# A change to a kernel

A Trainium2 kernel in raw Bass. Each change is traced through the code before it is run; then its result is given, and at the end why.

## The inputs

From the reference program:

~~~python
D_MODEL = 1024
BATCH = 1
SEQ = 512
DEPTH = 2
N_AB_LAYERS = (DEPTH + 1) // 2
N_C_LAYERS = DEPTH // 2
M_HEADS = 4
M_QK_DIM = 64
M_V_DIM = 128
M_CHUNK = 64
GATE_SOFTCAP = 15.0
G_HEADS = 4
G_K_DIM = 128
G_V_DIM = 128
G_CHUNK = 64
SHORT_CONV = 4
C_HEADS = 8
C_K_DIM = D_MODEL // C_HEADS
C_V_DIM = D_MODEL // C_HEADS
C_CHUNK = 32
D_FF = 2816
FFN_CONV = 3
EPS = 1e-6
M_QK = M_HEADS * M_QK_DIM
M_V = M_HEADS * M_V_DIM
G_QK = G_HEADS * G_K_DIM
G_V = G_HEADS * G_V_DIM
AB_SPLITS = (M_QK, M_QK, M_V, M_V, M_HEADS, M_HEADS, G_QK, G_QK, G_V, G_V, G_HEADS, G_HEADS)
AB_SPLIT_IDX = tuple(int(s) for s in np.cumsum(AB_SPLITS)[:-1])
AB_IN = sum(AB_SPLITS)
AB_MIX = M_V + G_V
C_K_TOTAL = C_HEADS * C_K_DIM
C_MIX = C_HEADS * C_V_DIM
C_IN = 2 * C_K_TOTAL + 2 * C_MIX
DEPTH_2 = 1
CHUNK = 64
HEAD_DIM = 64
POOL_WINDOWS = (2, 4, 8, 16)
POOL_WIDTH = D_MODEL // 4
POOL_GROUP = POOL_WIDTH // len(POOL_WINDOWS)
DSA_WIDTH = 3 * D_MODEL // 8
FOX_WIDTH = 3 * D_MODEL // 8
def setup_inputs(seed=0):
    out = dict(first_inputs(seed))
    for name, value in second_inputs(seed + 1).items():
        if name != "x":
            out[name + "_2"] = value
    return out
def setup_inputs(seed=0):
    import zlib
    import numpy as np
    out = dict(_drawn_inputs(seed))
    spreads = {}
    factors = {'norm_g_2': 8.0, 'pool_scale_2': 4.994, 'fox_bf_2': 3.394, 'final_g_2': 2.8}
    for name, (base, spread) in spreads.items():
        noise = np.random.default_rng([zlib.crc32(name.encode()), seed]).standard_normal(out[name].shape)
        drawn = base * np.exp(spread * noise) if base else spread * noise
        out[name] = __import__('jax').numpy.asarray(drawn.astype(out[name].dtype))
    for name, factor in factors.items():
        out[name] = (out[name] * factor).astype(out[name].dtype)
    return out
~~~

## The kernel

This version passes the check below. Parts that the changes do not touch are left out, as marked.

~~~python
from contextlib import ExitStack
import numpy as np
import concourse.bass as bass
from concourse import mybir
from concourse.alu_op_type import AluOpType as ALU
F32 = mybir.dt.float32
F32R = mybir.dt.float32r
U32 = mybir.dt.uint32
ACT = mybir.ActivationFunctionType
AX = mybir.AxisListType.X
P = 128
T = 512
NT = T // P
D = 1024
KD = D // P
# ... lines 16 to 20 left out
_CST = [("ident", P), ("ones", P), ("upper", P), ("causal", P), ("chunkdiag", P), ("levels", P * len(LEVELS)),
# ... lines 22 to 37 left out
class Chain:
    def __init__(self, eng, sem):
        self.eng, self.sem, self.base, self.n = eng, sem, 0, 0
    def link(self, ins):
        self.n += 1
        ins.then_inc(self.sem, 1)
        self.eng.wait_ge(self.sem, self.base + self.n)
    def loop(self, per_step, i):
        self.base, self.enter, self.n = self.base + self.n + i * per_step, (self.base + self.n, per_step), 0
    def end(self, steps):
        before, per_step = self.enter
        assert self.n == per_step, (self.n, per_step)
        self.base, self.n = before + per_step * steps, 0
# ... lines 51 to 55 left out
class Core:
    def __init__(self, nc, a):
# ... lines 58 to 63 left out
        self.ws = [(sb(f"w{s}_high", [P, D], F32R), sb(f"w{s}_low", [P, D], F32R)) for s in range(4)]
        self.y = sb("y_mix", [P, KD, T], F32)
        self.w = sb("w_ring", [P, 4, D], F32)
        self.sq = sb("sq", [P, 2, T], F32)
        self.rstd = sb("rstd", [P, T], F32)
        self.cst = sb("cst_sb", [P, NCST], F32)
        self.col = sb("col_sb", [P, NCOL], F32)
        self.epsc = sb("eps_col", [P, 1], F32)
# ... lines 72 to 79 left out
        self.ps = [nc.alloc_psum_tensor(f"bank{i}", [P, T], F32) for i in range(8)]
    def sb(self, name, shape, dtype=F32):
        return self.stack.enter_context(self.nc.sbuf_tensor(name, shape, dtype))
# ... lines 83 to 87 left out
    def load_ahead(self, sp, tiles, first=0, upto=0):
        for s, tile in enumerate(tiles):
# ... lines 90 to 93 left out
    def first_loads(self, sp, tiles, first=0):
# ... lines 95 to 127 left out
    def project(self, out, j, ready=None, first=0, last=KD):
        for m in range(first, last):
            if ready:
                ready(m)
            s = slice(m * P, (m + 1) * P)
            ins = self.product(out, [x[:, s] for x in self.ws[j]], [x[:, m, :] for x in (self.uh, self.ul)], m == 0, m == KD - 1)
        return ins
    def turn(self, out, x):
        for c in range(NT):
            s = slice(c * P, (c + 1) * P)
# ... lines 138 to 144 left out
    def here(self):
        return list(self.loads), self.base, self.products
    def go(self, state):
        loads, self.base, self.products = state
        self.loads = list(loads)
    def c(self, name, lo=0, hi=None):
        at, w = CST[name]
        return self.cst[:, at + lo:at + (w if hi is None else hi)]
# ... lines 153 to 155 left out
class Opening:
    def __init__(self, k, tag, gain, slots, turns, tile, product, extra=0):
        self.k, self.gain, self.slots, self.turns, self.tile, self.product, self.extra = k, gain, slots, turns, tile, product, extra
        self.u_high, self.u_low, self.squared, self.gathered, self.summed, self.chained, self.rooted = (
            k.sem(f"{s}_{tag}") for s in ("u_high", "u_low", "x_squared", "x_gathered", "x_summed", "x_chained", "x_rooted"))
    def high(self, act, m, lo=0, hi=T):
        k = self.k
        k.nc.scalar.activation(k.uh[:, m, lo:hi], k.x[:, m, lo:hi], ACT.Copy, scale=self.gain(m)).then_inc(self.u_high, 1)
    def low(self, dve, m):
        k = self.k
        dve.wait_ge(self.u_high, m + 1 + self.extra)
        k.nc.vector.scalar_tensor_tensor(k.ul[:, m, :], k.x[:, m, :], self.gain(m), k.uh[:, m, :].bitcast(F32), ALU.mult, ALU.subtract).then_inc(self.u_low, 1)
    def square(self, act, m, out):
        k = self.k
        k.nc.scalar.activation(out, k.x[:, m, :], ACT.Square).then_inc(self.squared, 1)
    def gather(self, dve, square):
        k = self.k
        for m in range(1, KD):
            dve.wait_ge(self.squared, m + 1)
            if m > 1:
                dve.wait_ge(self.gathered, m - 1)
            k.nc.vector.tensor_tensor(k.rn[:, :], square(0) if m == 1 else k.rn[:, :], square(m), ALU.add).then_inc(self.gathered, 1)
    def root(self, act):
        k = self.k
        act.wait_ge(self.summed, 1)
        Chain(act, self.chained).link(k.nc.scalar.activation(k.rn[:, :], k.ps[4][:, :], ACT.Ln, bias=k.epsc[:, 0:1], scale=1.0 / D))
        k.nc.scalar.activation(k.rn[:, :], k.rn[:, :], ACT.Exp, scale=-0.5).then_inc(self.rooted, 1)
    def one(self, pe, j, m):
        k, s = self.k, self.slots[j]
        c = slice(m * P, (m + 1) * P)
        return k.product(k.ps[s][:, :], [x[:, c] for x in k.ws[s]], [x[:, m, :] for x in (k.uh, k.ul)], m == 0, m == KD - 1)
    def project(self, pe, groups, ones=None):
# ... lines 188 to 205 left out
        for j in range(4):
# ... lines 207 to 211 left out
            if j == 1:
                if ones:
                    pe.wait_ge(ones, 16)
                pe.wait_ge(self.gathered, KD - 1)
                k.nc.tensor.matmul(k.ps[4][:, :], k.c("ones"), k.rn[:, :], start=True, stop=True).then_inc(self.summed, 1)
# ... lines 217 to 223 left out
def load_inputs(k, gain, gate, ahead):
# ... lines 225 to 227 left out
    op = Opening(k, "ab_in", gain, (3, 0, 1, 2), (0, 0, 0, 0), 0, 0)
# ... lines 229 to 232 left out
    with nc.Block() as block:
# ... lines 234 to 259 left out
        def _(act):
            nc.scalar.preload_act_table_set(LNEXP)
            act.wait_ge(gains_loaded, 16)
            for m in range(KD):
# ... lines 264 to 272 left out
                if m % 2:
                    op.square(act, m - 1, k.y[:, m - 1, :])
                    op.square(act, m, k.y[:, m, :])
            act.wait_ge(maxed, 2)
            nc.scalar.activation(t[:, 1:3, :], t[:, 1:3, :], ACT.Exp).then_inc(powered, 1)
# ... lines 278 to 284 left out
        def _(dve):
            nc.vector.memset(k.epsc[:, :], EPS).then_inc(eps_set, 1)
# ... lines 287 to 297 left out
            ch = Chain(dve, maxed)
# ... lines 299 to 302 left out
            ch2 = Chain(dve, bounded)
# ... lines 304 to 312 left out
class KTiles:
# ... lines 314 to 326 left out
        ins = k.product(k.ps[m][:, :], [x[:, m * P:(m + 1) * P] for x in k.ws[2 + s]], [x[:, :] for x in self.sp2[s]], start, stop)
# ... lines 328 to 333 left out
    def multiply(self, pe, free):
        k, last = self.k, self.tiles - 2
# ... lines 336 to 347 left out
        self.wait_tile(pe, last)
        for m in range(KD // 2):
            self.product(pe, 0, m, False, False)
        self.wait_tile(pe, last + 1)
# ... lines 352 to 356 left out
    def src(self, act, n, s=None):
        s = n if s is None else s
        self.k.nc.scalar.activation(self.sp2[s][0][:, :], self.src_tiles[:, bass.ds(n, 1), :].rearrange("p a t -> p (a t)"), ACT.Copy).then_inc(self.src_high, 1)
    def rest(self, dve, n, s=None):
        s = n if s is None else s
# ... lines 362 to 380 left out
class Halves:
    def __init__(self, k, tag, weights, order, heads, ahead=(), own=()):
        self.k, self.weights, self.order, self.ahead = k, weights, order, ahead
# ... lines 384 to 409 left out
    def high(self, act, j):
        k = self.k
        k.nc.scalar.activation(self.u[j][0], k.y[:, self.order[j], :], ACT.Copy).then_inc(self.src_high, 1)
    def low(self, dve, j):
        k = self.k
        dve.wait_ge(self.src_high, j + 1)
        k.nc.vector.tensor_tensor(self.u[j][1], k.y[:, self.order[j], :], self.u[j][0].bitcast(F32), ALU.subtract).then_inc(self.src_split, 1)
# ... lines 417 to 421 left out
        ins = k.product(k.ps[m][:, :], [x[:, c:c + P] for x in k.ws[s]], self.u[j], j == 0, j == KD - 1)
# ... lines 423 to 431 left out
def half_out(k, tag, half, gain_post, gain_next, reload=()):
    nc = k.nc
    mx = k.sb(f"mixed_sb_{tag}", [P, KD, T])
    op = Opening(k, tag, gain_next, (0, 1, 2, 3), (2, 2, 2, 2), KD, KD - 2, 1)
    moved, squared, gathered, summed, rooted, scaled, added, ln_done = (
        k.sem(f"{s}_{tag}") for s in ("moved", "squared", "gathered", "summed", "rooted", "scaled", "added", "ln_done"))
    held = KD // 2
    parts = [slice(0, T // 2), slice(T // 2, T)]
    def square(m):
        return mx[:, m + 2, :] if 2 <= m < 6 else k.sq[:, m % 2, :]
    with nc.Block() as block:
# ... lines 443 to 453 left out
        def _(pe):
# ... lines 455 to 460 left out
            pe.wait_ge(moved, held)
            pe.wait_ge(gathered, KD - 2)
            for i, c in enumerate(parts):
                nc.tensor.matmul(k.ps[i][:, c], k.c("ones"), k.rstd[:, c], start=True, stop=False)
            pe.wait_ge(squared, KD)
            for i, c in enumerate(parts):
                nc.tensor.matmul(k.ps[i][:, c], k.c("ones"), square(KD - 1)[:, c], start=False, stop=True).then_inc(summed, 1)
            op.project(pe, [(range(KD - 2), range(4))])
        @block.scalar
        def _(act):
            for s in range(2):
                k.wait_product(act, 3 + s)
                k.split_high(act, s, 2)
            act.wait_ge(half.mixed, held)
            half.split_high(act, 7)
            for m in range(KD):
                act.wait_ge(*((moved, m + 1) if m < held else (half.mixed, m + 1)))
                if m == 6:
                    act.wait_ge(gathered, 1)
                nc.scalar.activation(square(m), (mx[:, m, :] if m < held else k.ps[m][:, :]), ACT.Square).then_inc(squared, 1)
                if m == held - 1:
                    k.wait_product(act, 5)
                    k.split_high(act, 2, 2)
            k.split_high(act, 3, 2)
            ch = Chain(act, ln_done)
            for i, c in enumerate(parts):
                act.wait_ge(summed, i + 1)
                ch.link(nc.scalar.activation(k.rstd[:, c], k.ps[i][:, c], ACT.Ln, bias=k.epsc[:, 0:1], scale=1.0 / D))
                nc.scalar.activation(k.rstd[:, c], k.rstd[:, c], ACT.Exp, scale=-0.5).then_inc(rooted, 1)
            for i, c in enumerate(parts):
                act.wait_ge(added, i + 1)
                op.high(act, 0, c.start, c.stop)
            op.square(act, 0, mx[:, 0, :])
            for m in range(1, KD):
                act.wait_ge(added, m + 2)
                op.high(act, m)
                op.square(act, m, mx[:, m, :])
            op.split_high(act, 0)
            op.root(act)
            op.split_high(act, 1)
        @block.vector
        def _(dve):
            for s in range(2):
                k.split_low(dve, s, 7 + s, other=s == 0)
            half.split_low(dve, 7)
            for m in range(held):
                dve.wait_ge(half.mixed, m + 1)
                nc.vector.tensor_copy(mx[:, m, :], k.ps[m][:, :]).then_inc(moved, 1)
            for m in range(1, KD - 1):
                dve.wait_ge(squared, m + 1)
                if m > 1:
                    dve.wait_ge(gathered, m - 1)
                nc.vector.tensor_tensor(k.rstd[:, :], square(0) if m == 1 else k.rstd[:, :], square(m), ALU.add).then_inc(gathered, 1)
            def scale(m, c=slice(0, T)):
                nc.vector.scalar_tensor_tensor(mx[:, m, c], mx[:, m, c] if m < held else k.ps[m][:, c], gain_post(m), k.rstd[:, c], ALU.mult, ALU.mult).then_inc(scaled, 1)
            def add(m, c=slice(0, T), n=1):
                if m == 0 and reload:
                    dve.wait_ge(k.x_back, 16 * KD)
                dve.wait_ge(scaled, m + 1 + n)
                nc.vector.tensor_tensor(k.x[:, m, c], k.x[:, m, c], mx[:, m, c], ALU.add).then_inc(added, 1)
            for s in range(2, 4):
                k.split_low(dve, s, KD + s)
            for i, c in enumerate(parts):
                dve.wait_ge(rooted, i + 1)
                scale(0, c)
                add(0, c, i)
            for m in range(1, KD):
                scale(m)
                op.low(dve, m - 1)
                add(m)
            op.low(dve, KD - 1)
            op.gather(dve, lambda m: mx[:, m, :])
            for j in range(2):
                op.split_low(dve, j)
    k.count({s: 2 for s in range(4)}, split=4, uncounted=2)
@phase
def half_last(k, half, gain):
    nc = k.nc
    mx = k.sb("normed", [P, KD, T])
    sums = k.sb("square_sum", [P, T])
# ... lines 541 to 554 stand in the diff
        def _(pe):
            for m in range(held):
                half.product(pe, KD - 1, m)
            half.tile(pe, 6, range(held, KD))
            for m in range(held, KD):
# ... lines 560 to 601 stand in the diff
    nc, sem = k.nc, k.sem
    k.retire()
    taken, tap_done, conv_done, silu_done, mul_done, chained = (sem(f"{s}_up{tag}") for s in (
        "taken", "tap_done", "conv_done", "silu_done", "mul_done", "chained"))
    h = k.sb(f"hidden{tag}", [P, KF, T])
    cg = k.sb(f"conv_up{tag}", [P, 4, T])
    n = KF // 2
    up, down, mx = k.a["ffn_up"][layer], k.a["ffn_down"][layer], k.y
    k.opened()
    first = k.here()
    k.count({s: n for s in range(4)}, split=1)
    second = k.here()
    kt = KTiles(k, f"down{tag}", h, KF, down)
    op = Opening(k, f"down{tag}", gain_next, (0, 1, 2, 3), (0, 0, kt.pairs, kt.pairs), KF, KF - 2, 1)
    moved, squared, gathered, summed, rooted, scaled, added, ln_done = (
        sem(f"{s}_down{tag}") for s in ("moved", "squared", "gathered", "summed", "rooted", "scaled", "added", "ln_done"))
    k.clear_retired()
    held = KD // 2
    parts = [slice(0, T // 2), slice(T // 2, T)]
    gain_post = lambda m: k.p("gains", (4 * layer + 3) * KD + m)
    def coef(tile, j):
        return k.p("ffn", (layer * 2 * KF + tile) * 4 + j)
    def bank(i, s):
        return k.ps[s if isinstance(i, int) and i == 0 else 4 + s]
    def square(m):
        return mx[:, m + 2, :] if 2 <= m < 6 else k.sq[:, m % 2, :]
    with nc.Block() as block:
        @block.sync
        def _(sp):
            k.go(first)
            with sp.Fori(2, n) as i:
                for s in range(4):
                    k.wait_split(sp, 4 * i - 4 + s)
                    k.load(sp, s, up[bass.ds(4 * i + s, 1), :, :].rearrange("a p d -> p (a d)"))
            for s in range(2):
                k.wait_split(sp, 4 * n - 2 + s)
                k.load(sp, 2 + s, down[s * P:(s + 1) * P, :])
            for s in range(2):
                k.load(sp, s, ahead[s])
            k.go(second)
            kt.load(sp)
            for s in range(2):
                k.wait_split(sp, KF - 2 + s)
                k.load(sp, 2 + s, ahead[2 + s])
            for s in range(4):
                k.wait_split(sp, KF + s)
                k.load(sp, s, ahead[4 + s])
            k.ahead = 8
        @block.tensor
        def _(pe):
            k.go(first)
            def step(i, start):
                for s in range(4):
                    k.wait_split(pe, 4 * i + s)
                    if not start:
                        pe.wait_ge(conv_done, 4 * i - 3 + s)
                    k.project(bank(i, s)[:, :], s).then_inc(k.proj_done, 1)
            step(1, True)
            with pe.Fori(2, n) as i:
                step(i, False)
            k.go(second)
            def free(m):
                if m >= 4:
                    pe.wait_ge(conv_done, 4 * n - 7 + m)
            kt.multiply(pe, free)
            pe.wait_ge(moved, held)
            pe.wait_ge(gathered, KD - 2)
            for i, c in enumerate(parts):
                nc.tensor.matmul(k.ps[i][:, c], k.c("ones"), k.rstd[:, c], start=True, stop=False)
            pe.wait_ge(squared, KD)
            for i, c in enumerate(parts):
                nc.tensor.matmul(k.ps[i][:, c], k.c("ones"), square(KD - 1)[:, c], start=False, stop=True).then_inc(summed, 1)
            op.project(pe, [(range(KD - 2), range(4))])
        @block.scalar
        def _(act):
            k.go(first)
            def high(i, s):
                k.wait_product(act, 4 * i + s - 4)
                k.split_high(act, s, i)
            def step(i):
                start, after, last = (isinstance(i, int) and i == x for x in (0, 1, n - 1))
                for s in range(4):
# ... lines 684 to 687 left out
                    elif s >= 2 and not start and not last:
                        high(i + 1, s - 2)
                    elif last and s == 3:
# ... lines 691 to 695 left out
                    nc.scalar.activation(cg[:, s, :], bank(i, s)[:, :], ACT.Identity, bias=coef(4 * i + s, 3), scale=coef(4 * i + s, 2)).then_inc(tap_done, 1)
# ... lines 697 to 699 left out
                    if last and s == 1:
# ... lines 701 to 715 left out
            for m in range(KD):
                act.wait_ge(*((moved, m + 1) if m < held else (kt.mixed, m + 1)))
                if m == 6:
                    act.wait_ge(gathered, 1)
                nc.scalar.activation(square(m), (mx[:, m, :] if m < held else k.ps[m][:, :]), ACT.Square).then_inc(squared, 1)
            for s in range(2, 4):
                k.split_high(act, s, kt.pairs)
            ch = Chain(act, ln_done)
            for i, c in enumerate(parts):
                act.wait_ge(summed, i + 1)
                ch.link(nc.scalar.activation(k.rstd[:, c], k.ps[i][:, c], ACT.Ln, bias=k.epsc[:, 0:1], scale=1.0 / D))
                nc.scalar.activation(k.rstd[:, c], k.rstd[:, c], ACT.Exp, scale=-0.5).then_inc(rooted, 1)
            for i, c in enumerate(parts):
                act.wait_ge(added, i + 1)
                op.high(act, 0, c.start, c.stop)
            op.square(act, 0, mx[:, 0, :])
            for m in range(1, KD):
                act.wait_ge(added, m + 2)
                op.high(act, m)
                op.square(act, m, mx[:, m, :])
# ... lines 736 to 739 left out
        def _(dve):
            k.go(first)
            ch = Chain(dve, chained)
            def step(i):
                start, after, last = (isinstance(i, int) and i == x for x in (0, 1, n - 1))
                for s in range(4):
                    if last and s == 3:
                        k.split_low(dve, 2, 4 * n)
                    k.wait_product(dve, 4 * i + s)
                    nc.vector.tensor_tensor(bank(i, s)[:, :], bank(i, s)[:, :], k.rn[:, :], ALU.mult).then_inc(taken, 1)
# ... lines 750 to 753 left out
                    elif s >= 2 and not start and not last:
                        k.split_low(dve, s - 2, 4 * i + s + 2)
                    elif last and s == 2:
                        kt.rest(dve, 0)
                    dve.wait_ge(tap_done, 4 * i + s + 1)
                    ch.link(nc.vector.scalar_tensor_tensor(cg[:, s, 1:T], bank(i, s)[:, 0:T - 1], coef(4 * i + s, 1), cg[:, s, 1:T], ALU.mult, ALU.add))
                    nc.vector.scalar_tensor_tensor(cg[:, s, 2:T], bank(i, s)[:, 0:T - 2], coef(4 * i + s, 0), cg[:, s, 2:T], ALU.mult, ALU.add).then_inc(conv_done, 1)
# ... lines 761 to 771 left out
            for m in range(held):
                dve.wait_ge(kt.mixed, m + 1)
                nc.vector.tensor_copy(mx[:, m, :], k.ps[m][:, :]).then_inc(moved, 1)
            for m in range(1, KD - 1):
                dve.wait_ge(squared, m + 1)
                if m > 1:
                    dve.wait_ge(gathered, m - 1)
                nc.vector.tensor_tensor(k.rstd[:, :], square(0) if m == 1 else k.rstd[:, :], square(m), ALU.add).then_inc(gathered, 1)
            def scale(m, c=slice(0, T)):
                nc.vector.scalar_tensor_tensor(mx[:, m, c], mx[:, m, c] if m < held else k.ps[m][:, c], gain_post(m), k.rstd[:, c], ALU.mult, ALU.mult).then_inc(scaled, 1)
            def add(m, c=slice(0, T), n=1):
                dve.wait_ge(scaled, m + 1 + n)
                nc.vector.tensor_tensor(k.x[:, m, c], k.x[:, m, c], mx[:, m, c], ALU.add).then_inc(added, 1)
            for s in range(2, 4):
                k.split_low(dve, s, KF + s, other=s == 2)
            for i, c in enumerate(parts):
                dve.wait_ge(rooted, i + 1)
# ... lines 789 to 795 left out
            op.gather(dve, lambda m: mx[:, m, :])
# ... lines 797 to 812 left out
def hgrn2(k, weights, half):
# ... lines 814 to 817 left out
    scale = P ** -0.5
# ... lines 819 to 825 left out
    S = sb("c_S", [P, NT - 1, P], F32)
# ... lines 827 to 852 left out
    with nc.Block() as block:
# ... lines 854 to 867 left out
        def _(pe):
# ... lines 869 to 902 left out
            def norm(h):
                pe.wait_ge(osq_ready, h + 1)
                nc.tensor.matmul(b_kv[:, :], k.c("ones"), k.sq[:, 0, :], start=True, stop=True).then_inc(nrm_done, 1)
            def core(h):
# ... lines 907 to 937 left out
                for c in range(NT):
                    s = slice(c * P, (c + 1) * P)
# ... lines 940 to 955 left out
        def _(act):
            ch = Chain(act, ch_act)
# ... lines 958 to 960 left out
            def early(h):
                act.wait_ge(f_clamped, h + 1)
                ch.link(nc.scalar.activation(ef[:, :], fbuf[:, :], ACT.Exp, scale=-1.0))
                ch.link(nc.scalar.activation(sig[:, :], ef[:, :], ACT.Ln, bias=1.0))
                nc.scalar.activation(sig[:, :], sig[:, :], ACT.Exp, scale=-1.0).then_inc(sig_ready, 1)
            def log(h):
                act.wait_ge(ft_ready, h + 1)
                nc.scalar.activation(logf[:, :], fbuf[:, :], ACT.Ln).then_inc(logf_ready, 1)
# ... lines 969 to 979 left out
            def exps(h, l):
                act.wait_ge(diff_ready, x_at(h, l))
                d = blocks(dif[:, l % R, :], LEVELS[l])
                nc.scalar.activation(d[:, :, 0, :], d[:, :, 0, :], ACT.Exp, scale=-1.0)
                nc.scalar.activation(d[:, :, 1, :], d[:, :, 1, :], ACT.Exp).then_inc(lexp_ready, 1)
            def decay_keys(h):
                act.wait_ge(g_ready, h + 1)
                nc.scalar.activation(kdf[:, :], kdf[:, :], ACT.Exp, scale=-1.0).then_inc(kdf_ready, 1)
            def decay(h):
                if h:
                    act.wait_ge(s_ready, h)
                nc.scalar.activation(E[:, :], G[:, :], ACT.Exp).then_inc(e_ready, 1)
            def root(h):
                act.wait_ge(nrm_done, h + 1)
                ch.link(nc.scalar.activation(k.rstd[:, :], b_kv[:, :], ACT.Ln, bias=k.epsc[:, 0:1], scale=1.0 / P))
                nc.scalar.activation(k.rstd[:, :], k.rstd[:, :], ACT.Exp, scale=-0.5).then_inc(rs_ready, 1)
# ... lines 996 to 1001 left out
            def output(h):
# ... lines 1003 to 1007 left out
                nc.scalar.activation(k.sq[:, 0, :], osb[:, :], ACT.Square).then_inc(osq_ready, 1)
# ... lines 1009 to 1103 left out
        def _(dve):
            ch = Chain(dve, ch_dve)
# ... lines 1106 to 1115 left out
            def take(h, s, out, done):
                k.wait_product(dve, 4 * h + s)
                bank = b_o if h == 1 and s == 0 else k.ps[s]
                nc.vector.tensor_tensor(out[:, :], bank[:, :], k.rn[:, :], ALU.mult).then_inc(done, 1)
# ... lines 1120 to 1166 left out
            def out(h):
# ... lines 1168 to 1171 left out
                nc.vector.scalar_tensor_tensor(k.y[:, h, :], gate[:, :], k.p("cnorm", h), k.rstd[:, :], ALU.mult, ALU.mult).then_inc(y_ready, 1)
# ... lines 1173 to 1234 left out
def mlstm(k, weights, ahead):
# ... lines 1236 to 1264 left out
    (qk_taken, og_taken, v_taken, v_turned, v_ready, v_ones, tapped, convolved, qk_ready, og_clamped, og_ready, m_spread, bcm_ready, arg_ready, d_ready,
     d_masked, st_done, wt_ready, num_done, den_taken, squared, tot_ready, on_scaled, o_turned, y_ready, ch_act, ch_dve, ch_pool) = (sem("m_" + s) for s in (
         "qk_taken og_taken v_taken v_turned v_ready v_ones tapped convolved qk_ready og_clamped og_ready m_spread bcm_ready arg_ready d_ready "
         "d_masked st_done wt_ready num_done den_taken squared tot_ready on_scaled o_turned y_ready ch_act ch_dve ch_pool").split())
    def cs(c):
        return slice(c * P, (c + 1) * P)
# ... lines 1271 to 1276 left out
    with nc.Block() as block:
        @block.sync
        def _(sp):
            def spread_rows(out, kind, first, done):
                n = HA - first
                src = rows[kind * HA + first:(kind + 1) * HA, :].rearrange("(a h) t -> a h t", a=1).to_broadcast([P, n, T])
                sp.dma_start(out, src).then_inc(done, 16)
# ... lines 1284 to 1302 left out
        def _(pe):
            def project(h, s, lo=0, hi=KD):
                bank = b_qk(h) if s == 0 else k.ps[s]
# ... lines 1306 to 1315 left out
                for m in range(lo, hi):
                    ins = k.product(bank[:, :], [x[:, m * P:(m + 1) * P] for x in k.ws[s]], [x[:, m, :] for x in (k.uh, k.ul)],
# ... lines 1318 to 1320 left out
            def turn_rows(bank, rows):
                for kind, row in enumerate(rows):
                    for c in range(NT):
                        at = (kind * NT + c) * HA
                        ins = nc.tensor.transpose(bank[:, at:at + HA], row[:, cs(c)], k.c("ident", 0, HA)[0:HA, :])
                return ins
            def spread_row(bank, row, h):
                return nc.tensor.matmul(bank[:, :], k.c("sel", h * P, h * P + P)[0:HA, :], row, start=True, stop=True)
# ... lines 1329 to 1401 left out
        def _(act):
            ch = Chain(act, ch_act)
# ... lines 1404 to 1418 left out
            def sigmoid(h):
                og = ogs[h % 3]
                act.wait_ge(og_clamped, h + 1)
                ch.link(nc.scalar.activation(og, og, ACT.Exp, scale=-1.0))
                ch.link(nc.scalar.activation(og, og, ACT.Ln, bias=1.0))
                nc.scalar.activation(og, og, ACT.Exp, scale=-1.0).then_inc(og_ready, 1)
            def decays(h):
                act.wait_ge(arg_ready, h + 1)
                nc.scalar.activation(Ws[h % 2], Ws[h % 2], ACT.Exp, scale=-1.0).then_inc(d_ready, 1)
            def squares(h):
# ... lines 1429 to 1431 left out
                for i in range(NT):
                    ins = nc.scalar.activation(on[:, cs(i)], num(i), ACT.Square, accum_out=ss[:, i:i + 1])
                ins.then_inc(squared, 1)
            def normalize(h):
                act.wait_ge(tot_ready, h + 1)
                ch.link(nc.scalar.activation(tot[:, :], tot[:, :], ACT.Ln))
                ch.link(nc.scalar.activation(tot[:, :], tot[:, :], ACT.Exp, scale=-0.5))
# ... lines 1439 to 1441 left out
            def body(h):
# ... lines 1443 to 1466 left out
                if h == 2:
                    act.wait_ge(cols_done, 1)
                    nc.scalar.activation(k.cols[:, 3, :, :], k.cols[:, 3, :, :], ACT.Exp)
                    nc.scalar.activation(k.cols[:, 4:6, :, :], k.cols[:, 4:6, :, :], ACT.Exp, scale=-1.0).then_inc(cols_exp, 1)
# ... lines 1471 to 1475 left out
            ch.link(nc.scalar.activation(r_sp, r_f, ACT.Exp, scale=-CAP))
            nc.scalar.activation(r_sp, r_sp, ACT.Ln, bias=1.0).then_inc(f_soft, 1)
# ... lines 1478 to 1481 left out
            nc.scalar.activation(r_abs, r_abs, ACT.Exp, scale=-1.0)
            nc.scalar.activation(A[:, 0:1], k.p("adt", 0)[0:HA], ACT.Exp)
            ch.link(nc.scalar.activation(r_b, r_b, ACT.Exp, scale=-1.0))
            nc.scalar.activation(r_abs, r_abs, ACT.Ln, bias=1.0).then_inc(a_soft, 1)
            decays(0)
            act.wait_ge(m_cols, 1)
            nc.scalar.activation(mcols[:, 1, :, :], mcols[:, 1, :, :], ACT.Exp).then_inc(e_ready, 1)
            ch.link(nc.scalar.activation(r_b, r_b, ACT.Ln, bias=1.0))
            nc.scalar.activation(r_b, r_b, ACT.Exp, scale=-1.0).then_inc(b_ready, 1)
# ... lines 1491 to 1521 left out
        def _(dve):
            ch = Chain(dve, ch_dve)
            def take(h, s, out, done):
                k.wait_product(dve, 3 * h + s)
                return nc.vector.tensor_tensor(out, (b_qk(h) if s == 0 else k.ps[s])[:, :], k.rn[:, :], ALU.mult).then_inc(done, 1)
# ... lines 1527 to 1564 left out
            def totals(h):
# ... lines 1566 to 1573 left out
                dve.wait_ge(squared, h + 1)
# ... lines 1575 to 1579 left out
            def body(h):
# ... lines 1581 to 1603 left out
                if h == 1:
                    dve.wait_ge(gb_in, 32)
                    dve.wait_ge(cols_ready, 1)
                    last = k.bcg[:, 0, :, :].rearrange("p h (c l) -> p h c l", l=P)[:, :, :, P - 1]
                    nc.vector.tensor_copy(k.cols[:, 5, :, :], last)
                    ch.link(nc.vector.tensor_tensor(k.cols[:, 3, :, :], k.cols[:, 1, :, :], last, ALU.subtract))
# ... lines 1610 to 1649 left out
def delta(k, weights, out_tiles):
# ... lines 1651 to 1653 left out
    scale = P ** -0.5
# ... lines 1655 to 1659 left out
    S = sb("g_S", [P, NT - 1, P], F32)
# ... lines 1661 to 1675 left out
    order = [(0, 0), (1, 0), (2, 0), (3, 0), (0, 1), (1, 1)]
    for h in range(H):
        order += [(s, g) for s, g in ((3, h + 1), (0, h + 2), (1, h + 2), (2, h + 1)) if g < H]
    seq = {tile: n for n, tile in enumerate(order)}
# ... lines 1680 to 1682 left out
    def cs(c):
        return slice(c * P, (c + 1) * P)
# ... lines 1685 to 1698 left out
    with nc.Block() as block:
        @block.sync
        def _(sp):
            more = k.first_loads(sp, [weights[s, :, :] for s in range(4)])
            for n, (s, h) in enumerate(order):
# ... lines 1704 to 1717 left out
        def _(pe):
            def project(s, h, lo, hi):
                for m in range(lo, hi):
# ... lines 1721 to 1731 left out
                    bank = qk1[s][0] if s < 2 and h == 1 else k.ps[s]
                    ins = k.product(bank[:, :], [x[:, m * P:(m + 1) * P] for x in k.ws[s]], [x[:, m, :] for x in (k.uh, k.ul)],
# ... lines 1734 to 1736 left out
            def turn(bank, x):
                for c in range(NT):
                    ins = nc.tensor.transpose(bank[:, cs(c)], x[:, cs(c)], k.c("ident"))
                return ins
            def four(bank, lhsT, rhs):
                for c in range(NT):
                    ins = nc.tensor.matmul(bank[:, cs(c)], lhsT[:, cs(c)], rhs[:, cs(c)], start=True, stop=True)
                return ins
            def norms(h):
# ... lines 1746 to 1749 left out
                nc.tensor.matmul(bq[:, :], k.c("ones"), k.sq[:, 0, :], start=True, stop=True)
                nc.tensor.matmul(bk[:, :], k.c("ones"), k.sq[:, 1, :], start=True, stop=True).then_inc(nrm_qk, 1)
# ... lines 1752 to 1891 left out
        def _(act):
            ch = Chain(act, ch_act)
# ... lines 1894 to 1897 left out
            def tap(h, i):
# ... lines 1899 to 1902 left out
                bank, x = qk1[i] if h == 1 else qk[i]
                nc.scalar.activation(x[:, :], bank[:, :], ACT.Copy, scale=k.p("gconv", 12 * h + 4 * i + 3)).then_inc(qk_tapped, 1)
# ... lines 1905 to 1909 left out
            def silu_qk(h, i):
# ... lines 1911 to 1916 left out
                ins = nc.scalar.activation(k.sq[:, i, :], qk[i][1][:, :], ACT.Square)
# ... lines 1918 to 1924 left out
            def roots(h):
# ... lines 1926 to 1929 left out
                nc.scalar.activation(k.rstd[:, :], bq[:, :], ACT.Ln, bias=k.epsc[:, 0:1])
                ch.link(nc.scalar.activation(rk[:, :], bk[:, :], ACT.Ln, bias=k.epsc[:, 0:1]))
                nc.scalar.activation(rk[:, :], rk[:, :], ACT.Exp, scale=-0.5)
                nc.scalar.activation(k.rstd[:, :], k.rstd[:, :], ACT.Exp, scale=-0.5).then_inc(rqk_ready, 1)
            def decays(h):
                act.wait_ge(arg_ready, h + 1)
                nc.scalar.activation(dec[:, :], dec[:, :], ACT.Exp, scale=-1.0).then_inc(dec_ready, 1)
            def decay_query(h):
                if h:
                    act.wait_ge(qd_ready, h)
                nc.scalar.activation(EG[:, :], k.bcg[:, 0, h, :], ACT.Exp, scale=-1.0).then_inc(eg_ready, 1)
# ... lines 1941 to 1952 left out
            def squares(h):
                act.wait_ge(on_ready, h + 1)
                for c in range(NT):
                    ins = nc.scalar.activation(nwT[:, cs(c)], on[:, cs(c)], ACT.Square, accum_out=ss[:, c:c + 1])
                ch.link(ins)
            def normalize(h):
                act.wait_ge(eps_set, 1)
                ch.link(nc.scalar.activation(ss[:, :], ss[:, :], ACT.Ln, bias=epsp[:, 0:1], scale=1.0 / P))
                ch.link(nc.scalar.activation(ss[:, :], ss[:, :], ACT.Exp, scale=-0.5))
# ... lines 1962 to 2062 left out
        def _(pool):
            ch = Chain(pool, ch_pool)
# ... lines 2065 to 2113 left out
        def _(dve):
            ch = Chain(dve, ch_dve)
            def take(h, i):
                k.wait_product(dve, seq[i, h])
                bank = qk1[i][0] if i < 2 and h == 1 else k.ps[i]
                nc.vector.tensor_tensor(bank[:, :], bank[:, :], k.rn[:, :], ALU.mult).then_inc(qk_taken if i < 2 else v_taken, 1)
# ... lines 2120 to 2122 left out
            def convolve(h, i):
                bank, x = (b2, v) if i == 2 else (qk1 if h == 1 else qk)[i]
                dve.wait_ge(*((v_tapped, h + 1) if i == 2 else (qk_tapped, 2 * h + i + 1)))
                for t in (2, 1, 0):
                    ins = nc.vector.scalar_tensor_tensor(x[:, 3 - t:T], bank[:, 0:T - 3 + t], k.p("gconv", 12 * h + 4 * i + t), x[:, 3 - t:T], ALU.mult, ALU.add)
# ... lines 2128 to 2134 left out
            def unit(h):
                dve.wait_ge(rqk_ready, h + 1)
                nc.vector.tensor_tensor(kk[:, :], kk[:, :], rk[:, :], ALU.mult)
                nc.vector.tensor_tensor(q[:, :], q[:, :], k.rstd[:, :], ALU.mult).then_inc(qk_ready, 1)
# ... lines 2139 to 2240 left out
OFF = [0, P, 3 * P, 6 * P, 10 * P]
@phase
def shared_inputs(k, weights, pool_w, ahead):
# ... lines 2244 to 2251 left out
    sc = k.bias
# ... lines 2253 to 2259 left out
    (pw_loaded, pool_used, bank_free, rows_taken, ln_done, f_ready, turned, iw_ready, dots_done, relu_ready,
     relu_used, pool_ready, pool_done, ch_dve, ch_act) = (sem("s_" + s) for s in (
         "pw_loaded pool_used bank_free rows_taken ln_done f_ready turned iw_ready dots_done relu_ready "
# ... lines 2263 to 2265 left out
    with nc.Block() as block:
        @block.sync
        def _(sp):
            sp.dma_start(pw[:, :, :], pool_w).then_inc(pw_loaded, 16)
            for s, tile in enumerate(ahead):
# ... lines 2271 to 2279 left out
        def _(pe):
            def project(lo, hi):
                for n, m in (divmod(i, KD) for i in range(lo, hi)):
# ... lines 2283 to 2285 left out
                    ins = k.project(k.ps[n % 4][:, :], n % 4, first=m, last=m + 1)
# ... lines 2287 to 2294 left out
            for n, (t, h) in enumerate(items):
# ... lines 2296 to 2299 left out
                r = slice(DI * (h % 4), DI * (h % 4) + DI)
# ... lines 2301 to 2312 left out
        def _(act):
            ch = Chain(act, ch_act)
# ... lines 2315 to 2320 left out
            ch.link(nc.scalar.activation(r_n[0:HF], r_n[0:HF], ACT.Exp, scale=-1.0))
            nc.scalar.activation(r_n[0:HF], r_n[0:HF], ACT.Ln, bias=1.0).then_inc(ln_done, 1)
            high(6)
            high(7)
            for n, (t, h) in enumerate(items):
# ... lines 2326 to 2328 left out
                if n in (2, 11, 19):
                    high(NW + (2, 11, 19).index(n))
# ... lines 2331 to 2344 left out
        def _(dve):
            ch = Chain(dve, ch_dve)
            def take(n, out, done=bank_free):
                k.wait_product(dve, n)
                nc.vector.tensor_tensor(out, k.ps[n % 4][:, :], k.rn[:, :], ALU.mult).then_inc(done, 1)
# ... lines 2350 to 2363 left out
            for n, (t, h) in enumerate(items):
# ... lines 2365 to 2374 left out
                if n == 5:
                    dve.wait_ge(ln_done, 1)
                    ch.link(nc.vector.tensor_tensor(r_f[0:HF], r_f[0:HF], r_n[0:HF], ALU.add))
                    nc.vector.tensor_tensor_scan(r_F[0:HF], r_f[0:HF], r_f[0:HF], 0.0, ALU.add, ALU.max).then_inc(f_ready, 1)
                if n in (3, 11, 19):
                    i = (3, 11, 19).index(n)
                    take(4 + i, (pv[:, 0, :], pv[:, 1, :], pg[:, 0, :])[i])
            take(7, pg[:, 1, :])
            for i in range(2):
# ... lines 2384 to 2392 left out
                for half in range(2):
                    r = slice(64 * half, 64 * half + 64)
# ... lines 2395 to 2397 left out
            for n, out in enumerate((k.q0, k.k0, k.g_raw)):
# ... lines 2399 to 2405 left out
class Choice:
    def __init__(self, k, done):
        self.k, self.done, self.n = k, done, 0
        self.m8 = k.sb("choice_max8", [P, NT, 8], F32)
        self.steps = [(kind, t) for r in range(TOPK // 8) for kind in range(2) for t in range(1, NT)]
    def some(self, dve, n):
        nc = self.k.nc
        for kind, t in self.steps[self.n:self.n + n]:
            s, m = self.k.bias[:, OFF[t]:OFF[t + 1]], self.m8[:, t, :]
            if self.n >= NT - 1:
                dve.wait_ge(self.done, self.n - NT + 2)
            ins = nc.vector.match_replace(s, m, s, NEG) if kind else nc.vector.max(m, s)
            ins.then_inc(self.done, 1)
            self.n += 1
    def finish(self, dve):
        nc, bias = self.k.nc, self.k.bias
        self.some(dve, len(self.steps))
        dve.wait_ge(self.done, self.n)
        nc.vector.tensor_copy(bias[:, 0:P], self.k.c("chunkdiag")).then_inc(self.done, 1)
        nc.vector.tensor_scalar(bias[:, P:OFF[4]], bias[:, P:OFF[4]], NEG / 2, -BIG, ALU.is_gt, ALU.mult).then_inc(self.done, 1)
        dve.wait_ge(self.done, self.n + 2)
@phase
def attention(k, fox_weights, dsa_weights, half):
# ... lines 2429 to 2450 left out
    with nc.Block() as block:
# ... lines 2452 to 2468 left out
        def _(pe):
            def project(i, lo, hi):
                for n in range(lo, hi):
# ... lines 2472 to 2478 left out
                    ins = k.project(k.ps[s][:, :], s, first=m, last=m + 1)
                    if m == KD - 1:
                        ins.then_inc(k.proj_done, 1)
            def scores(i, n):
# ... lines 2483 to 2487 left out
                for a, t in items[n:n + 2]:
                    r = slice(DH * a, DH * a + DH)
# ... lines 2490 to 2551 left out
        def _(act):
# ... lines 2553 to 2561 left out
            def body(i):
                nxt2, end = i < NP - 1, i == NP - 1
                def exp(n):
                    act.wait_ge(max_ready, NI * i + n + 1)
                    l = L[:, n % R, 0:(items[n][1] + 1) * P]
                    nc.scalar.activation(l, l, ACT.Exp, bias=st[:, n, 0:1], accum_out=st[:, n, 1:2]).then_inc(exp_done, 1)
# ... lines 2568 to 2627 left out
        def _(dve):
# ... lines 2629 to 2644 left out
            def body(i):
# ... lines 2646 to 2649 left out
                for n, (a, t) in enumerate(items):
# ... lines 2651 to 2659 left out
                    b = k.fb[:, 2 * i + a, 0:w] if fox else k.bias[:, OFF[t]:OFF[t + 1]]
# ... lines 2661 to 2671 left out
                    if i < NP - 1 and n in (1, 4, 6):
                        take(i + 1, (1, 4, 6).index(n))
# ... lines 2674 to 2685 left out
def program(nc, a):
# ... lines 2687 to 2692 left out
    with ExitStack() as s:
        k.bcg = s.enter_context(nc.sbuf_tensor("delta_bc", [P, 2, HA, T], F32))
# ... lines 2695 to 2706 left out
    with ExitStack() as s:
        k.fb = s.enter_context(nc.sbuf_tensor("forget_bc", [P, HF, T], F32))
        k.bias = s.enter_context(nc.sbuf_tensor("choice_bias", [P, OFF[4]], F32))
# ... lines 2710 to 2715 left out
def constants():
    i = np.arange(P)
    s, l = i[:, None], i[None, :]
    parts = {
        "ident": s == l,
        "ones": np.ones((P, P)),
# ... lines 2722 to 2729 left out
    return np.concatenate([np.asarray(parts[n], np.float32) for n, _ in _CST], 1)
def columns(d):
# ... lines 2732 to 2742 left out
    parts = {
# ... lines 2744 to 2751 left out
    return np.concatenate([parts[n] for n, _ in _COLS], 1)
def tiles(w):
    return w.reshape(KD, P, -1, P).transpose(2, 1, 0, 3).reshape(-1, P, D)
ORDER2 = (0, 1, 5, 6, 7, 2, 3, 4)
def halves(w, order=range(KD)):
    w = w.reshape(KD, P, 2, T)[list(order)]
    return w.reshape(4, 2, P, 2, T).transpose(3, 0, 2, 1, 4).reshape(8, P, D)
def layout_ffn(d):
    up = np.stack([tiles(w.reshape(D, 2, KF, P).transpose(0, 2, 1, 3).reshape(D, 2 * FF)) for w in d["ffn_w_up"]])
    return {"x": d["x"][0].T, "cst": constants(), "col": columns(d), "ffn_up": up, "ffn_down": d["ffn_w_down"]}
def layout_c(d):
    w = d["c_w_in"][0].reshape(D, 4, HC, P)[:, [1, 0, 3, 2]].transpose(0, 2, 1, 3).reshape(D, 4 * HC * P)
    return {"c_in": tiles(w), "c_out": halves(d["c_w_out"][0])}
def layout_ab(d):
    w = d["ab_w_in"][0]
    cut = lambda lo, n: w[:, lo:lo + n]
    gate = np.zeros((D, P), np.float32)
    for i, lo in enumerate((1536, 1540, 3592, 3596)):
# ... lines 2770 to 2777 left out
def layout_2(d):
# ... lines 2779 to 2784 left out
    gate = np.zeros((D, P), np.float32)
# ... lines 2786 to 2795 left out
def kernel(**inputs):
# ... lines 2797 to 2802 left out
    aps["out"] = nc.dram_tensor("out", (D, T), F32, kind="ExternalOutput").ap()
# ... lines 2804 to 2806 left out
~~~

## The check

Each version is built for the chip and then run in the instruction-level simulator with its race detector on. The run must end, and the outputs must be finite and agree with the reference within bounds. A version can fail by a data race, a semaphore race, a deadlock, NaN or inf, wrong values, a read of memory that it has not written, or a refusal by the build. The simulator fills memory that was never written with NaN and refuses most reads of bytes that still belong to an earlier tile.

## Change 1, to the kernel above

~~~diff
--- before.py
+++ after.py
@@ -541,14 +541,17 @@
     added, squared, gathered, summed, rooted, ln_done, scaled, normed, stored = (k.sem(f"{s}_two") for s in (
         "added", "squared", "gathered", "summed", "rooted", "ln_done", "scaled", "normed", "stored"))
     held, kept = KD // 2, 3
+    parts = [slice(0, T // 2), slice(T // 2, T)]
+    last = lambda i: k.ps[KD - 1 if i else 2]
+    done = [kept, KD - 1, *range(kept + 1, KD - 1)]
     square = lambda m: k.y[:, m, :]
     total = lambda m: k.x[:, m, :] if m < kept else k.ps[m][:, :]
-    order = [m for pair in zip(range(kept, KD), list(range(kept)) + [None] * KD) for m in pair if m is not None]
+    order = [m for pair in zip(done, list(range(kept)) + [None] * KD) for m in pair if m is not None]
     with nc.Block() as block:
         @block.sync
         def _(sp):
             for n, m in enumerate(order):
-                sp.wait_ge(*((scaled, m + 1) if m < kept else (normed, m + 1 - kept)))
+                sp.wait_ge(*((scaled, m + 1) if m < kept else (normed, done.index(m) + 1)))
                 sp.dma_start(k.a["out"][m * P:(m + 1) * P, :], mx[:, m, :]).then_inc(stored, 16)
             sp.wait_ge(stored, 16 * KD)
         @block.tensor
@@ -560,42 +563,66 @@
                 half.product(pe, KD - 2, m)
                 half.product(pe, KD - 1, m)
             pe.wait_ge(added, kept)
-            pe.wait_ge(gathered, KD - 2)
-            nc.tensor.matmul(k.ps[0][:, :], k.c("ones"), sums[:, :], start=True, stop=False)
-            pe.wait_ge(squared, KD)
-            nc.tensor.matmul(k.ps[0][:, :], k.c("ones"), square(KD - 1), start=False, stop=True).then_inc(summed, 1)
+            pe.wait_ge(gathered, KD - 3)
+            for i, c in enumerate(parts):
+                nc.tensor.matmul(k.ps[i][:, c], k.c("ones"), sums[:, c], start=True, stop=False)
+            pe.wait_ge(squared, KD - 1)
+            for i, c in enumerate(parts):
+                nc.tensor.matmul(k.ps[i][:, c], k.c("ones"), square(KD - 2)[:, c], start=False, stop=False)
+            for i, c in enumerate(parts):
+                pe.wait_ge(squared, KD + i)
+                nc.tensor.matmul(k.ps[i][:, c], k.c("ones"), square(KD - 1)[:, c], start=False, stop=True).then_inc(summed, 1)
         @block.scalar
         def _(act):
             nc.scalar.preload_act_table_set(LNEXP)
             act.wait_ge(half.mixed, held)
             half.split_high(act, 7)
-            for m in range(KD):
+            for m in range(KD - 1):
                 act.wait_ge(added, m + 1)
                 nc.scalar.activation(square(m), total(m), ACT.Square).then_inc(squared, 1)
                 if m < kept:
                     nc.scalar.activation(mx[:, m, :], k.x[:, m, :], ACT.Copy, scale=gain(m))
-            act.wait_ge(summed, 1)
-            Chain(act, ln_done).link(nc.scalar.activation(k.rstd[:, :], k.ps[0][:, :], ACT.Ln, bias=k.epsc[:, 0:1], scale=1.0 / D))
-            nc.scalar.activation(k.rstd[:, :], k.rstd[:, :], ACT.Exp, scale=-0.5).then_inc(rooted, 1)
+            for i, c in enumerate(parts):
+                act.wait_ge(added, KD + i)
+                nc.scalar.activation(square(KD - 1)[:, c], last(i)[:, c], ACT.Square).then_inc(squared, 1)
+            ch = Chain(act, ln_done)
+            for i, c in enumerate(parts):
+                act.wait_ge(summed, i + 1)
+                ch.link(nc.scalar.activation(k.rstd[:, c], k.ps[i][:, c], ACT.Ln, bias=k.epsc[:, 0:1], scale=1.0 / D))
+                nc.scalar.activation(k.rstd[:, c], k.rstd[:, c], ACT.Exp, scale=-0.5).then_inc(rooted, 1)
         @block.gpsimd
         def _(pool):
-            pool.wait_ge(rooted, 1)
-            for m in range(kept):
+            for i, c in enumerate(parts):
+                pool.wait_ge(rooted, i + 1)
+                ins = nc.gpsimd.tensor_tensor(mx[:, 0, c], mx[:, 0, c], k.rstd[:, c], ALU.mult)
+            ins.then_inc(scaled, 1)
+            for m in range(1, kept):
                 nc.gpsimd.tensor_tensor(mx[:, m, :], mx[:, m, :], k.rstd[:, :], ALU.mult).then_inc(scaled, 1)
         @block.vector
         def _(dve):
             half.split_low(dve, 7)
             for m in range(KD):
                 dve.wait_ge(half.mixed, m + 1)
-                nc.vector.tensor_tensor(total(m), k.x[:, m, :], k.ps[m][:, :], ALU.add).then_inc(added, 1)
-                if 2 <= m < KD:
+                if m < KD - 1:
+                    nc.vector.tensor_tensor(total(m), k.x[:, m, :], k.ps[m][:, :], ALU.add).then_inc(added, 1)
+                else:
+                    for i, c in enumerate(parts):
+                        nc.vector.tensor_tensor(last(i)[:, c], k.x[:, m, c], k.ps[m][:, c], ALU.add).then_inc(added, 1)
+                if 2 <= m < KD - 1:
                     dve.wait_ge(squared, m)
                     if m > 2:
                         dve.wait_ge(gathered, m - 2)
                     nc.vector.tensor_tensor(sums[:, :], square(0) if m == 2 else sums[:, :], square(m - 1), ALU.add).then_inc(gathered, 1)
+            def scale(m, bank, c=slice(0, T)):
+                return nc.vector.scalar_tensor_tensor(mx[:, m, c], bank[:, c], gain(m), k.rstd[:, c], ALU.mult, ALU.mult)
             dve.wait_ge(rooted, 1)
-            for m in range(kept, KD):
-                nc.vector.scalar_tensor_tensor(mx[:, m, :], k.ps[m][:, :], gain(m), k.rstd[:, :], ALU.mult, ALU.mult).then_inc(normed, 1)
+            scale(kept, k.ps[kept], parts[0])
+            scale(KD - 1, last(0), parts[0])
+            dve.wait_ge(rooted, 2)
+            scale(kept, k.ps[kept], parts[1]).then_inc(normed, 1)
+            scale(KD - 1, last(1), parts[1]).then_inc(normed, 1)
+            for m in range(kept + 1, KD - 1):
+                scale(m, k.ps[m]).then_inc(normed, 1)
     k.count({s: 2 for s in range(4)}, uncounted=8)
 @phase
 def ffn(k, tag, layer, gain_next, ahead):
~~~

### Trace

1. The diff, in order.
- Names: `parts` (columns 0–255 and 256–511), `last(0)` = bank 2, `last(1)` = bank 7, `done` = [3, 7, 4, 5, 6]. `order` is built from `done`.
- Sync: stores of `mx[:, m]` with m ≥ 3 wait `normed` at `done.index(m) + 1`.
- PE: the sum of squares splits into bank 0 columns 0–255 and bank 1 columns 256–511. `gathered` target drops to 5, `squared` targets become 7, 8, 9, and `summed` gets 2 increments.
- ACT: squares 0–6 whole and square 7 in halves. Ln/Exp run in halves, with two `ln_done` links and two `rooted` increments.
- Pool: `mx[:, 0]` in halves, one `scaled` increment for both.
- DVE: the add for m = 7 goes in halves into bank 2 and bank 7, one fewer gather, and new `scale` order for m = 3 and 7.

2. Semaphore totals. `added`: m = 0..6 give 7, and the two halves bring it to 9. ACT waits `added` m + 1 = 1..7, then `KD + i` = 8, 9. `squared`: 7 + 2 = 9; PE waits 7, 8, 9. `gathered`: `if 2 <= m < KD - 1` gives m = 2..6, so 5, and PE waits `KD - 3` = 5. `summed` 2, waited at 1 and 2. `rooted` 2, waited at 1 and 2 by Pool and DVE. `normed`: m = 3, m = 7, then 4, 5, 6, so 5. `scaled`: 1 + 2 = 3. Each of these has one incrementing engine, so no wait can be met by a competing source.

3. Is the sum of squares complete? At m = 2 DVE waits `squared` ≥ 2 and forms square 0 + square 1. At m = 3 it adds square 2, and at m = 6 it waits `squared` ≥ 6 and `gathered` ≥ 4 and adds square 5. So `sums` holds squares 0–5. PE adds `square(KD - 2)` = 6 and `square(KD - 1)` = 7. All eight appear once, and `start=True` occurs only on the first matmul per bank.

4. Two accumulation groups are now open together. The Trainium skill's PSUM page says that a second `first_mm` in the same bank and quadrant clears the bits of the first. Here `k.ps[i][:, c]` puts group 0 in bank 0 and group 1 in bank 1, so neither start touches the other's bits.

5. Bank 1 as a new target: could DVE still be reading mixer output from it? `pe.wait_ge(added, kept)` waits for 3, so the adds for m = 0, 1, 2 have read banks 0, 1, 2. `total(m)` for m < 3 is `k.x`, so ACT never reads banks 0–2 for those squares. Bank 1 is free at the first new matmul.

6. Bank 2 as the home of half of tile 7. Its mixer result is read at m = 2 by `nc.vector.tensor_tensor(total(m), ...)`. Is that read finished before DVE overwrites the bank at m = 7? At m = 3 DVE waits `squared` ≥ 3, and ACT's square 2 waits `added` ≥ 3, which the m = 2 add increments on completion. The overwrite lies behind that chain. PE's last product into bank 2 lies behind `half.mixed` ≥ 3. No other printed line writes bank 2.

7. The split add. First trip: DVE reads bank 7 columns 0–255 and writes bank 2; `added` = 8. Second trip: it reads and writes bank 7 columns 256–511 in place; `added` = 9. Meanwhile ACT, released at 8, reads `last(0)`, bank 2. DVE is then in bank 7, so there is no shared bank. Had the first half stayed in bank 7, ACT and DVE would have met there. ACT reads bank 7 only at `added` ≥ 9, when DVE goes on to wait `rooted`. Each add has one PSUM input and an SBUF `k.x`, and writes fp32, which the PSUM page allows to VectorE.

8. Square 7 in halves. ACT writes `y[:, 7]` columns 256–511 while PE at `squared` ≥ 8 reads columns 0–255: disjoint bytes. PE reads the second half only at 9. An earlier reader of `y[:, 7]` might be `half.split_low(dve, 7)`, but that sits on DVE's queue ahead of every add, and ACT has waited for those adds.

9. Roots. ACT waits `summed` ≥ 1 and reads bank 0 while PE may be writing bank 1. The link after Ln orders the Exp over the same bytes; links wait 1 then 2 on `ln_done`. The second Ln writes `rstd` columns 256–511, while DVE and Pool read columns 0–255 after `rooted` ≥ 1. Those are disjoint too. While ACT reads bank 1, DVE reads banks 3 and 2, and bank 7 only after `rooted` ≥ 2.

10. DVE's last scales. `scale(kept, k.ps[kept], parts[0])` and `scale(KD - 1, last(0), parts[0])` need `rstd` first halves and bank 2, whose write is behind `rooted` through ACT's `added` waits. After `rooted` ≥ 2 come the second halves with `normed` 1 and 2, then full rows 4, 5, 6 from banks 4–6, reading the whole `rstd`. `k.x` is not modified for rows ≥ 3, and bank m holds `total(m)` for 3–6. Operands have the same form as before: PSUM in0, column scalar, SBUF in1.

11. Does `normed` = 1 cover the unmarked first half of row 3? It is earlier on the same DVE queue. The VectorE queue is strict FIFO per the TensorE page, and its DRAIN paragraph speaks of the next op not starting until the pipe empties; the stale reads it warns of are those with no semaphore, whereas here a completion increment of a later op stands between. The passing code publishes pairs that way in `unit(h)`, where `kk` is written without an increment and `qk_ready` follows on `q`. Row 7 is covered likewise by `normed` = 2.

12. Pool row 0: the first half carries no increment, and `ins.then_inc(scaled, 1)` falls on the second. The GPSIMD page warns that consecutive Pool instructions are not a barrier between cores. Here, though, both instructions give each core its own partitions, each core takes them in order, and the increment needs all eight cores done with the second. Neither half reads what the other wrote. The store of row 0 waits `scaled` ≥ 1, so it sees both. Rows 1 and 2 follow `rooted` ≥ 2, so the whole `rstd` is ready.

13. Stores. `order` = 3, 0, 7, 1, 4, 2, 5, 6: eight distinct rows. Waits: row 3 at `normed` 1, row 7 at 2, row 4 at 3, row 5 at 4, row 6 at 5; rows 0, 1, 2 at `scaled` 1, 2, 3. Each matches its producer. `stored` reaches 128 = `16 * KD`.

14. Cycle check: DVE's m = 7 adds need `half.mixed` ≥ 8 and, through the m = 6 waits ahead of them on DVE's queue, `squared` ≥ 6 and `gathered` ≥ 4; ACT's halves need those adds; PE needs the squares; ACT's roots need PE; DVE's scales need the roots. PE waits `gathered` ≥ 5, met after square 5, with no wait on PE's later work. The chain is acyclic.

15. Weighing: no fault was found. The riskiest new access is the use of bank 2 for half of tile 7, closed by the `squared` ≥ 3 wait at m = 3 and by the `added` ≥ 8 and 9 waits on ACT. A smaller residue is the unmarked first half on Pool. The forecast is that this version passes.

Verdict before the run: it passes the check (chance of passing: 92 in 100).

### Result

The version passed the check.

## Why change 1 passed

A near version failed with a data race:

~~~text
PsumBankConflict: PSUM bank conflict (core 0): Activation READ(bank7) and the earlier DVE WRITE(bank7) both use PSUM bank 7, partitions 0-31, and nothing orders them: the earlier instruction is DVE instruction #1635 and engine Activation is only synchronized with DVE instructions through #1634.
Prior Instruction I-13680 : DVE TensorTensor out=[dt.float32@bank7_set+256:[[512, 128], [1, 256]]] in=[dt.float32@x_res_set+3840:[[4096, 128], [1, 256]], dt.float32@bank7_set+256:[[512, 128], [1, 256]]] op=AluOpType.add  update:S[added_two]++1
[cut]
~~~

From that version to this one (the hunks that bear on the fault; one other is left out):

~~~diff
--- before.py
+++ after.py
@@ -543,12 +543,14 @@
     held, kept = KD // 2, 3
     parts = [slice(0, T // 2), slice(T // 2, T)]
+    last = lambda i: k.ps[KD - 1 if i else 2]
+    done = [kept, KD - 1, *range(kept + 1, KD - 1)]
     square = lambda m: k.y[:, m, :]
     total = lambda m: k.x[:, m, :] if m < kept else k.ps[m][:, :]
-    order = [m for pair in zip(range(kept, KD), list(range(kept)) + [None] * KD) for m in pair if m is not None]
+    order = [m for pair in zip(done, list(range(kept)) + [None] * KD) for m in pair if m is not None]
     with nc.Block() as block:
         @block.sync
         def _(sp):
             for n, m in enumerate(order):
-                sp.wait_ge(*((scaled, m + 1) if m < kept else (normed, m + 1 - kept)))
+                sp.wait_ge(*((scaled, m + 1) if m < kept else (normed, done.index(m) + 1)))
                 sp.dma_start(k.a["out"][m * P:(m + 1) * P, :], mx[:, m, :]).then_inc(stored, 16)
             sp.wait_ge(stored, 16 * KD)
@@ -583,5 +585,5 @@
             for i, c in enumerate(parts):
                 act.wait_ge(added, KD + i)
-                nc.scalar.activation(square(KD - 1)[:, c], total(KD - 1)[:, c], ACT.Square).then_inc(squared, 1)
+                nc.scalar.activation(square(KD - 1)[:, c], last(i)[:, c], ACT.Square).then_inc(squared, 1)
             ch = Chain(act, ln_done)
             for i, c in enumerate(parts):
@@ -602,6 +604,9 @@
             for m in range(KD):
                 dve.wait_ge(half.mixed, m + 1)
-                for c in parts if m == KD - 1 else (slice(0, T),):
-                    nc.vector.tensor_tensor(total(m)[:, c], k.x[:, m, c], k.ps[m][:, c], ALU.add).then_inc(added, 1)
+                if m < KD - 1:
+                    nc.vector.tensor_tensor(total(m), k.x[:, m, :], k.ps[m][:, :], ALU.add).then_inc(added, 1)
+                else:
+                    for i, c in enumerate(parts):
+                        nc.vector.tensor_tensor(last(i)[:, c], k.x[:, m, c], k.ps[m][:, c], ALU.add).then_inc(added, 1)
                 if 2 <= m < KD - 1:
                     dve.wait_ge(squared, m)
~~~

The riskiest place is tile 7, added in two halves while ACT squares it. ACT is released at `added` ≥ `KD + i`, so at 8 it squares the first half while DVE may still run the second add, which reads and writes bank 7.

`last = lambda i: k.ps[KD - 1 if i else 2]` keeps them apart: the first sum goes to bank 2, and ACT touches bank 7 only at `added` ≥ 9. Bank 2 is free, because at m = 3 DVE waits `squared` ≥ 3, behind the m = 2 add that read it.

The near version wrote both halves to `total(m)[:, c]` and squared `total(KD - 1)[:, c]`, both bank 7. Its message names DVE #1635, the `bank7_set+256` add into `k.ps[7]`, with Activation synchronized only through #1634, likely the first half's add. Columns were disjoint, yet the bank was shared. The rule is in the message, and the Trainium skill's PSUM page says the same: engines must be kept apart by bank × quadrant, not by address.

In the kernel before the change, one whole-tile add preceded the square, and DVE read bank 7 again only after `rooted`.

The trace in hindsight. Step 7 decided it: it has ACT on bank 2 while DVE is in bank 7, and says that a first half left in bank 7 would make them meet, which the near version's message bears out. Step 6 supports it by freeing bank 2. Step 8 names `half.split_low(dve, 7)` as a possible reader of `y`, though its body is left out. The pass settles, for the simulator, the unmarked first halves of steps 11 and 12; their behaviour on a chip was not run.

To carry over. When a whole-tile PSUM update is split into halves so another engine can start on the first, check that the engine's read and the second half's update lie in different banks, since disjoint columns of one bank still conflict.
